# A change to a kernel

A Trainium2 kernel in Tile. Each change is traced through the code before it is run; then its result is given, and at the end why.

## The inputs

From the reference program:

~~~python
D_MODEL = 1024
BATCH = 1
SEQ = 1024
DEPTH = 1
EXPAND = 2
D_MIX = EXPAND * D_MODEL
D_SSD = D_MIX // 2
D_MLA = D_MIX - D_SSD
SSD_HEAD_DIM = 64
SSD_HEADS = D_SSD // SSD_HEAD_DIM
SSD_GROUPS = 2
SSD_HPG = SSD_HEADS // SSD_GROUPS
SSD_STATE = 128
CONV_WIDTH = 4
CHUNK = 128
MLA_HEADS = 8
QK_NOPE = 64
QK_ROPE = 32
QK_DIM = QK_NOPE + QK_ROPE
V_HEAD = D_MLA // MLA_HEADS
Q_LORA = 384
KV_LORA = 256
ROPE_THETA = 10000.0
Q_BLOCK = 128
D_FF = 2816
N_MOD = 9
EPS = 1e-6
D_CONV = D_SSD + 2 * SSD_GROUPS * SSD_STATE
IN_WIDTHS = (D_SSD, D_SSD, SSD_GROUPS * SSD_STATE, SSD_GROUPS * SSD_STATE,
             SSD_HEADS, Q_LORA, KV_LORA, QK_ROPE)
D_IN_PROJ = sum(IN_WIDTHS)
IN_SPLITS = tuple(int(v) for v in np.cumsum(IN_WIDTHS)[:-1])
kernel_name = "hymba_ssd_mla_macaron_adaln"
~~~

The reference program's inputs, by name, type and shape:

~~~text
x: float32 [1, 1024, 1024]
c: float32 [1, 1024]
positions: int32 [1, 1024]
w_ada: float32 [1, 1024, 9216]
b_ada: float32 [1, 9216]
norm_ffn1: float32 [1, 1024]
ffn1_w_gate: float32 [1, 1024, 2816]
ffn1_w_up: float32 [1, 1024, 2816]
ffn1_w_down: float32 [1, 2816, 1024]
norm_mix: float32 [1, 1024]
w_in: float32 [1, 1024, 3248]
conv_w: float32 [1, 4, 1536]
conv_b: float32 [1, 1536]
dt_bias: float32 [1, 16]
a_log: float32 [1, 16]
d_skip: float32 [1, 16]
ssd_norm_w: float32 [1, 1024]
q_norm_w: float32 [1, 384]
w_uq: float32 [1, 384, 768]
kv_norm_w: float32 [1, 256]
w_ukv: float32 [1, 256, 1536]
mla_norm_w: float32 [1, 1024]
w_out: float32 [1, 2048, 1024]
norm_ffn2: float32 [1, 1024]
ffn2_w_gate: float32 [1, 1024, 2816]
ffn2_w_up: float32 [1, 1024, 2816]
ffn2_w_down: float32 [1, 2816, 1024]
norm_final: float32 [1024]
~~~

## The kernel

This version passes the check below. Parts that the changes do not touch are left out, as marked.

~~~python
import itertools
import math
from contextlib import ExitStack, nullcontext
import numpy as np
import concourse.bass as bass
import concourse.tile as tile
from concourse import bacc, mybir
from concourse.bass_utils import run_bass_kernel_spmd
F32 = mybir.dt.float32
F32R = mybir.dt.float32r
I32 = mybir.dt.int32
AF = mybir.ActivationFunctionType
# ... lines 13 to 16 left out
P = 128
S = 1024
D = 1024
KT = 8
# ... lines 21 to 45 left out
NSIDE = [0, 0, 3, 3, 3, 3, 3, 2]
WOP = 4
NOUT = 4
NWAIT = (2, 3)
LWAIT = 2
NADD = 5
NSUM = 1
# ... lines 53 to 59 stand in the diff
TWO_PI = 2.0 * math.pi
def _wrapped(n):
    from decimal import Decimal, getcontext
    getcontext().prec = 60
    pi = Decimal("3.14159265358979323846264338327950288419716939937510582097494")
    two = 2 * pi
# ... lines 66 to 69 left out
def _dec_pieces(r, bits, n=3):
    from decimal import Decimal
    out = []
    for i in range(n - 1):
        f = float(r)
        if f == 0.0:
            out.append(0.0)
# ... lines 77 to 80 left out
        out.append(float(p))
        r = r - Decimal(p)
    out.append(float(np.float32(float(r))))
    return out
def _two_pi_pieces():
    from decimal import Decimal
    return _dec_pieces(2 * Decimal("3.14159265358979323846264338327950288419716939937510582097494"), 12)
class Layer:
    def __init__(self, ctx, tc, io):
        self.ctx, self.tc, self.nc, self.io = ctx, tc, tc.nc, io
        nc = self.nc
        pool = lambda name, bufs, **k: ctx.enter_context(tc.tile_pool(name=name, bufs=bufs, **k))
        self.const = pool("const", 1)
# ... lines 94 to 100 stand in the diff
        self.dram = pool("dram", 1, space=DRAM)
        self.mmp = pool("mmp", 2, space=PSUM)
        self.dnp = pool("dnp", 4, space=PSUM)
        self.kc = self.const.tile([P, NCONST], F32, name="kc")
        self.kv = self.const.tile([P, NV], F32, name="kv")
        nc.sync.dma_start(out=self.kv, in_=io["vecs"])
# ... lines 107 to 114 left out
    def open_weights(self, nraw, nsplit, size, blocks=False, first=False):
        if self.wctx is not None:
# ... lines 117 to 119 left out
        self.wts = self.wctx.enter_context(self.tc.tile_pool(name="wts", bufs=1, side="right", reuse_waits="tile"))
        self.wraw, self.wsplit, self.wsize, self.blocks, self.nparts = nraw, nsplit, size, blocks, 0
        raw, split = ("raw", F32, nraw, size), (("whi", F32R, nsplit, size), ("wlo", F32R, nsplit, size))
# ... lines 123 to 126 left out
        for name, dt, bufs, n in tags:
            self.wts.tile([P, n], dt, name=name, bufs=bufs)
    def open_down(self):
# ... lines 130 to 132 left out
        self.wts = self.wctx.enter_context(self.tc.tile_pool(name="wts", bufs=1, side="right", reuse_waits="tile"))
        self.wsplit, self.wsize, self.blocks = 3, 512, False
        for name, dt, bufs in (("r22", F32, 4), ("r11", F32, 4), ("r12", F32, 4), ("r21", F32, 4), ("wlo", F32R, 3), ("whi", F32R, 3)):
            self.wts.tile([P, 512], dt, name=name, bufs=bufs)
    def raw(self, src, shape):
        n = int(np.prod(shape))
        t = self.wts.tile([P, self.wsize], F32, name="raw", bufs=self.wraw)[:, :n]
        v = t if len(shape) == 1 else t.rearrange("p (a b) -> p a b", b=shape[1])
        self.nc.sync.dma_start(out=v, in_=src)
        return v
    def split(self, src, shape):
        return self.parts(self.raw(src, shape), shape)
    def parts(self, r, shape, engine=None, tag=None):
        nc = self.nc
        n = int(np.prod(shape))
        if self.blocks and tag is None:
            self.nparts += 1
        if self.blocks and tag is None and self.nparts % 4 == 0:
            hi, lo = [self.wts.tile([P, self.wsize], F32, name="comb", bufs=2).bitcast(F32R)[:, :n] for _ in range(2)]
        elif tag == "3":
            hi, lo = [self.wts.tile([P, 512], F32R, name=x, bufs=1)[:, :n] for x in ("whi3", "wlo3")]
        else:
            hi = self.wts.tile([P, self.wsize], F32R, name="whi", bufs=self.wsplit)[:, :n]
            lo = self.wts.tile([P, self.wsize], F32R, name="wlo", bufs=self.wsplit)[:, :n]
        if len(shape) > 1:
            hi = hi.rearrange("p (a b) -> p a b", b=shape[1])
            lo = lo.rearrange("p (a b) -> p a b", b=shape[1])
        self.made = nc.scalar.copy(out=hi, in_=r)
        (engine or nc.vector).tensor_tensor(out=lo, in0=r, in1=hi.bitcast(F32), op=ALU.subtract)
        return hi, lo
    def mm3(self, out, lhs, rhs, first=True, last=True, skip=False):
        nc = self.nc
        n = len(lhs)
        for i in range(n):
# ... lines 167 to 169 left out
            nc.tensor.matmul(out=out, lhsT=al, rhs=bh, start=False, stop=last and i == n - 1, skip_group_check=skip)
    def mm_k(self, out, w, h, ks):
        self.mm3(out, [self.krows(w)[k] for k in ks], [self.krows(h)[k] for k in ks], first=ks[0] == 0, last=ks[-1] == KT - 1)
# ... lines 173 to 190 left out
    def ada_use(self, m, col, n, ps):
# ... lines 192 to 199 left out
        elif kind == 2:
# ... lines 201 to 208 left out
    def ada_half(self, m, half, tp):
        src = self.io["w_ada"].rearrange("(p j) n -> p j n", j=8)
        acc = self.tmp.tile([P, 512], F32, name="t")
        for jj in range(4):
            n0 = m * 1024 + half * 512
            r = self.raw(src[:, 2 * jj:2 * jj + 2, n0:n0 + 512], (2, 512))
# ... lines 215 to 221 left out
    def ada_vec(self, m, tp):
        for half in range(2):
            yield from self.ada_half(m, half, tp)
    def rms(self, parts, n, tp, out, w=512, summed=False, slow=False):
# ... lines 226 to 228 left out
        for x in () if summed else parts:
            sq = self.tmp.tile([P, 512], F32, name="t")[:, 0:w]
            self.squared = nc.scalar.activation(out=sq, in_=x, func=AF.Square)
            if acc is None:
                acc = sq
            else:
                nc.vector.tensor_tensor(out=acc, in0=acc, in1=sq, op=ALU.add)
# ... lines 236 to 249 left out
        out.append(self.across(dg, w))
        yield
    def diagonals(self, r, nt):
# ... lines 253 to 256 left out
        nc.vector.tensor_tensor(out=rl, in0=r, in1=rh.bitcast(F32), op=ALU.subtract)
        out = []
        for x in (rh.bitcast(F32), rl):
# ... lines 260 to 262 left out
            out.append(d)
        return out
    def across(self, dg, w):
        pb = self.bank()[:, 0:w]
        for i, d in enumerate(dg):
            self.nc.tensor.matmul(out=pb, lhsT=self.ones_r, rhs=d, start=i == 0, stop=i == 1)
        rb = self.tmp.tile([P, 512], F32, name="rs", bufs=2)[:, 0:w]
        self.nc.scalar.copy(out=rb, in_=pb)
        return rb
    def rsqrt(self, total, n, nt):
# ... lines 273 to 278 left out
        for _ in range(3):
# ... lines 280 to 286 left out
    def norm_split(self, x, r, scale, shift, hi, lo, tp, engine=None):
# ... lines 288 to 290 left out
        if shift is None:
            nc.scalar.copy(out=hi, in_=t)
            nc.vector.tensor_tensor(out=lo, in0=t, in1=hi.bitcast(F32), op=ALU.subtract)
        else:
            nc.scalar.activation(out=hi, in_=t, func=AF.Identity, bias=shift)
            if engine is not None:
                nc.scalar.activation(out=t, in_=t, func=AF.Identity, bias=shift)
                return engine.tensor_tensor(out=lo, in0=t, in1=hi.bitcast(F32), op=ALU.subtract)
            return nc.vector.scalar_tensor_tensor(out=lo, in0=t, scalar=shift, in1=hi.bitcast(F32), op0=ALU.add, op1=ALU.subtract)
    def ada_norm(self, xT, b, hh, hT, tp, spread=(), order=None, make=None, scale=False):
        out = []
        yield from self.rms([self.cols(xT, j, hh * 512, 512) for j in order or range(KT)], D, tp, out, slow=order is not None)
        if make is not None:
            hT.append(make())
        if scale:
            self.r1 = out[0]
            return
        for j in range(KT):
            self.ada_tile(xT, b, hh, j, out[0], hT, tp, self.nc.gpsimd if j in spread else None)
            if j % 2:
                yield
    def ada_tile(self, xT, b, hh, j, r, hT, tp, engine=None):
        return self.norm_split(self.cols(xT, j, hh * 512, 512), r, self.scl[:, 8 * b + j:8 * b + j + 1],
                        self.mod[:, 24 * b + j:24 * b + j + 1], hT[hh][0][:, j], hT[hh][1][:, j], tp, engine)
    def big(self, hh):
        hi = self.main.tile([P, KT, 512], F32R, name=f"bh{hh}")
        lo = self.main.tile([P, KT, 512], F32R, name=f"bl{hh}")
        return hi, lo
    def krows(self, pair, c=slice(None)):
        return [(pair[0][:, k, c], pair[1][:, k, c]) for k in range(pair[0].shape[1])]
    def cols(self, xT, j, c0, n):
        if isinstance(xT, list):
            return xT[c0 // 512][:, j, c0 % 512:c0 % 512 + n]
        return xT[:, j, c0:c0 + n]
    def second_half(self, x, r, b, hT, s2, rest, tp):
        nc = self.nc
        f = lambda x: x.bitcast(F32)
        (h0, l0), (h1, l1) = hT
# ... lines 329 to 336 left out
        for j in order:
# ... lines 338 to 340 left out
            nc.vector.tensor_tensor(out=l1[:, j], in0=t[j], in1=f(h1[:, j]), op=ALU.subtract)
        yield None
        def whole(j):
            u[j] = self.tmp.tile([P, 512], F32, name="t")
            tt(u[j], f(h0[:, j]), f(l0[:, j]), ALU.add)
        def tt(o, x, y, op):
            return nc.vector.tensor_tensor(out=o, in0=x, in1=y, op=op)
        def split(src, dst, j):
            nc.scalar.copy(out=dst[0][:, j], in_=src)
            self.made = tt(dst[1][:, j], src, f(dst[0][:, j]), ALU.subtract)
        for j in range(4):
            whole(j)
            tt(t[j + 4], t[j], t[j + 4], ALU.add)
            tt(t[j], u[j], t[j], ALU.subtract)
            tt(u[j], t[j + 4], u[j], ALU.subtract)
            split(u[j], s2, j)
            split(t[j + 4], s1, j)
        for j in range(4):
            split(t[j], s3, j)
            whole(j + 4)
            tt(u[j + 4], u[j + 4], u[j], ALU.subtract)
            split(u[j + 4], s4, j)
        half = lambda p, i: (p[0][:, 4 * i:4 * i + 4], p[1][:, 4 * i:4 * i + 4])
        yield {1: half(hT[0], 0), 2: half(hT[0], 1), 3: s4, 4: half(hT[1], 1), 5: s1, 6: s2, 7: s3}
    def weight_blocks(self, w, t):
        nc = self.nc
        r1 = self.raw(w[t], (8, P))
        r2 = self.raw(w[t + 1], (8, P))
        ta, tb = [self.wts.tile([P, 1024], F32, name="comb", bufs=2).rearrange("p (a b) -> p a b", b=P) for _ in range(2)]
        b11, b21, b12, b22 = r1[:, 0:4], r1[:, 4:8], r2[:, 0:4], r2[:, 4:8]
        tt = lambda o, x, y, op: nc.vector.tensor_tensor(out=o, in0=x, in1=y, op=op)
        tt(tb[:, 0:4], b22, b12, ALU.subtract)
        tt(ta[:, 0:4], tb[:, 0:4], b11, ALU.add)
        tt(ta[:, 4:8], b12, b11, ALU.subtract)
        tt(tb[:, 4:8], b21, ta[:, 0:4], ALU.subtract)
        out = {}
        def get(n):
            if n not in out:
                src, names = next(x for x in ((r1, (1, 2)), (ta, (6, 5)), (tb, (7, 4)), (b22, (3,))) if n in x[1])
                hi, lo = self.parts(src, (4 * len(names), P), tag="3" if n == 3 else "")
                for i, m in enumerate(names):
                    out[m] = [(hi[:, 4 * i + k], lo[:, 4 * i + k]) for k in range(4)]
            return out[n]
        return get
    def seven(self, A, B, new):
        nc = self.nc
        res = {}
        ps = {}
        def product(n, out, first):
            self.mm3(out, B(n), self.krows(A[n]), first=first, skip=not first)
        def add(sb, bank):
            nc.vector.tensor_tensor(out=sb, in0=sb, in1=bank, op=ALU.add)
        def kept():
# ... lines 394 to 433 stand in the diff
            with self.tc.tile_pool(name=f"ffn{b}", bufs=5, reuse_waits="tile") as tp:
                self.gate_up(hT, ab, wg, wu, bp, tp, side, begin, ws, [lambda n=n: block(0, n) for n in early[0]],
                             [lambda n=n: block(0, n) for n in early[1]])
            self.open_down()
            with self.tc.tile_pool(name=f"down{b}", bufs=1, reuse_waits="tile") as dp:
                return self.down(A, lambda c, n: block(c, n, dp), xd, wd, b, side2(dp), mid, quarters)
    def gate_up(self, hT, ab, wg, wu, bp, tp, side, begin, ws, early, early2):
        nc = self.nc
        pending = []
        def blocks_out():
            while True:
                for _ in range(2):
                    if pending:
                        pending.pop(0)()
                yield
        def tt(o, x, y, op):
            nc.vector.tensor_tensor(out=o, in0=x, in1=y, op=op)
        def put(n, x, p):
            def go():
                hi = tp.tile([P, 512], F32R, name="gh", bufs=5)
                nc.scalar.copy(out=hi, in_=x)
                lo = x.bitcast(F32R)
                tt(lo, x, hi.bitcast(F32), ALU.subtract)
                c, k = divmod(p, 4)
                for i, y in enumerate((hi, lo)):
                    nc.gpsimd.dma_start(out=ab[c][n - 1, :, k, i], in_=y)
            pending.append(go)
        def made(a, k, p):
            new = lambda: tp.tile([P, 512], F32, name="g", bufs=NG)
            if k == (0, 1):
                s1, s2 = new(), new()
                a["s2"] = s2
                tt(s1, a[0, 1], a[1, 1], ALU.add)
                tt(s2, s1, a[0, 0], ALU.subtract)
                tt(a[0, 1], a[0, 0], a[0, 1], ALU.subtract)
                for n, x in ((1, a[0, 0]), (4, a[1, 1]), (5, s1), (7, a[0, 1])):
                    put(n, x, p)
            if k == (1, 0):
                s4 = new()
                tt(s4, a[1, 0], a["s2"], ALU.subtract)
                for n, x in ((2, a[1, 0]), (6, a["s2"]), (3, s4)):
                    put(n, x, p)
        def load(t):
            ws[t] = self.pair(wg, wu, t)
        def gateup_mm(ps, t, hh, i, ks=range(KT)):
            self.mm_k(ps[i], ws[t][i], hT[hh], ks)
        first = {}
        def act(ps, t, hh):
            a = first[t, hh] = tp.tile([P, 512], F32, name="g", bufs=NG)
            nc.scalar.activation(out=a, in_=ps[0], func=AF.Silu)
            tt(a, a, ps[1], ALU.mult)
        def gateup(t, hh):
            ps = [None]
            def g():
                m = self.mm()
                ps[0] = [m[:, 0], m[:, 1]]
                gateup_mm(ps[0], t, hh, 0)
            def u():
                gateup_mm(ps[0], t, hh, 1)
                act(ps[0], t, hh)
# ... lines 494 to 499 stand in the diff
                o = res[k]
# ... lines 501 to 537 stand in the diff
        for f in early2:
            f()
        self.weave(held[1:], [side, out])
        while pending:
            next(out)
        self.weave([], [side], drain=True)
    def down(self, A, block, xd, wd, b, side, mid, quarters):
        nc = self.nc
        x = self.main.tile([P, KT, S], F32, name="x32")
        xT = [x[:, :, 0:512], x[:, :, 512:1024]]
        R, X, V, kept = {}, {}, {}, {}
        tt = lambda o, x, y, op: nc.vector.tensor_tensor(out=o, in0=x, in1=y, op=op)
        last = len(CHUNKS) - 1
        use = {1: (0, 0), 2: (0, 0), 6: (1, 0), 5: (1, 1), 3: (1, 0), 7: (1, 1), 4: (0, 1)}
        src = {1: "r11", 2: "r21", 5: "r11", 3: "r22", 7: "r12", 4: "r21"}
        def weights(c, name):
            n = CHUNKS[c]
            k0 = 8 * c + (n if name[1] == "2" else 0)
            for p in range(4):
                t = self.wts.tile([P, 512], F32, name=name, bufs=4)[:, 0:n * P].rearrange("p (a b) -> p a b", b=P)
                nc.sync.dma_start(out=t, in_=wd[2 * p + (name[2] == "2"), :, k0:k0 + n])
                R[c, name, p] = t
        def residual():
            tiles = [(o, hh) for hh in range(2) for o in range(KT)]
            for o, hh in tiles:
                t = self.tmp.tile([P, 512], F32, name="rs", bufs=2)
                nc.sync.dma_start(out=t, in_=xd[:, o, hh * 512:hh * 512 + 512])
                ready.append((t, o, hh))
                if len(ready) == 2:
                    yield
                    add(*ready.pop(0))
# ... lines 569 to 574 stand in the diff
                tt(xT[hh][:, o], xT[hh][:, o], t, ALU.add)
        def unit(c, n, p, c0=0, w=512):
            def go():
                r = lambda name: R[c, name, p]
                if n == 6:
                    ta, tb = [self.tmp.tile([P, 512], F32, name="t")[:, 0:CHUNKS[c] * P].rearrange("p (a b) -> p a b", b=P) for _ in range(2)]
                    tt(ta, r("r22"), r("r12"), ALU.subtract)
                    tt(tb, ta, r("r11"), ALU.add)
                    tt(r("r11"), r("r12"), r("r11"), ALU.subtract)
                    tt(r("r21"), r("r21"), tb, ALU.subtract)
                    nc.scalar.copy(out=r("r12"), in_=ta)
# ... lines 586 to 599 stand in the diff
                ps = (V if n in (2, 5, 3) else X)[p][:, cs]
                first = n in (1, 2, 5)
                self.mm3(ps, self.krows((hi, lo)), [(h[:, cs], l[:, cs]) for h, l in A[n]], first=first, skip=not first)
                i, hh = use[n]
                o = 2 * p + i
                xs = xT[hh][:, o, cs]
                gate = self.gat[:, 8 * b + o:8 * b + o + 1]
                if c == 0 and n in (1, 6, 5, 4):
                    nc.scalar.activation(out=xs, in_=ps, func=AF.Copy, scale=gate)
                else:
                    self.evicted = nc.vector.scalar_tensor_tensor(out=xs, in0=ps, scalar=gate, in1=xs, op0=ALU.mult, op1=ALU.add)
            return go
        for n in (1, 2, 6):
            if n not in A:
                block(0, n)
            for name in {1: ("r11",), 2: ("r21",), 6: ("r12", "r22")}[n]:
                weights(0, name)
        for n in (5, 3, 7, 4):
            if n not in A:
                block(0, n)
        then = {5: "r11", 3: "r22", 7: "r12", 4: "r21"}
        for c in range(last + 1):
            for n in (1, 2, 6, 5, 3, 7, 4):
                if n == 1:
                    for p in range(4):
                        X[p] = self.dn()
                if n == 2:
                    for p in (0, 2):
                        m = self.mm()
# ... lines 629 to 635 stand in the diff
                        weights(c + 1, then[n])
            if c == 0:
                self.weave([], [side], drain=True)
                side = residual()
            if c == 1:
                self.weave([], [side], drain=True)
                side = None
        self.wide_banks, self.free_banks = True, []
        gens = [mid(xT)]
# ... lines 645 to 657 stand in the diff
            self.weave([], gens, drain=True)
            while True:
                done = [next(g, self) for g in tail]
                if done == [self, self]:
                    break
        self.wide_banks = False
        return xT
    def weave(self, units, gens=(), drain=False):
        for u in units:
            u()
            for g in gens:
                if g is not None:
                    next(g, None)
        if drain:
            for g in gens:
                if g is not None:
                    for _ in g:
                        pass
    def paced(self, gen, steps):
        for n in steps:
            for _ in range(n):
                next(gen, None)
            yield
        yield from gen
    def rope_tables(self, rp):
# ... lines 683 to 685 left out
        long = self.tmp.tile([P, 512], F32, name="rs", bufs=2).rearrange("p (a b) -> p a b", b=P)
# ... lines 687 to 693 left out
        def ts(i, s1, o1, s2=None, o2=None, o=None):
            o = new() if o is None else o
            if o2 is None:
                nc.vector.tensor_scalar(out=o, in0=i, scalar1=s1, scalar2=None, op0=o1)
            else:
                nc.vector.tensor_scalar(out=o, in0=i, scalar1=s1, scalar2=s2, op0=o1, op1=o2)
            return o
        def fma(i, s, j, o=None):
            o = new() if o is None else o
            nc.vector.scalar_tensor_tensor(out=o, in0=i, scalar=float(s), in1=j, op0=ALU.mult, op1=ALU.add)
            return o
        def rnd(i, unit):
            m = 1.5 * 2.0 ** 23 * unit
# ... lines 707 to 753 left out
    def load_rope(self, t, row, engine=None):
        for k, i in enumerate((0, 0, 1, 2)):
# ... lines 756 to 758 left out
    def run(self):
        nc, tc, io = self.nc, self.tc, self.io
        xT = self.main.tile([P, KT, S], F32, name="x32")
# ... lines 762 to 765 left out
        ws = {}
        hT = [self.big(0)]
        with tc.tile_pool(name="start", bufs=2, reuse_waits="tile") as st:
            p0, r1 = self.startup(xT, hT, st, ws)
        hT.append(self.big(1))
        self.hT = []
# ... lines 772 to 778 stand in the diff
        x3_d = self.dram.tile([P, KT, S], F32, name="x3_d")
# ... lines 780 to 786 stand in the diff
                 self.first_tiles2(xT, hT, x3_d), lambda xT: self.finish(xT, 0, 512, None), quarters, {}, homes, ((1, 2), (6, 5)))
    def startup(self, xT, hT, st, ws):
        nc, io = self.nc, self.io
        src = io["w_ada"].rearrange("(p j) n -> p j n", j=8)
        raws, accs = {}, {}
        def load(q):
            raws[q] = st.tile([P, 2, 8, 256], F32, name="ada0") if q < 2 else self.main.tile([P, 2, 8, 256], F32, name=("bh1", "bl1")[q - 2])
            for m in range(2):
                nc.sync.dma_start(out=raws[q][:, m], in_=src[:, :, m * 1024 + q * 256:m * 1024 + q * 256 + 256])
# ... lines 796 to 827 left out
        def features(q):
            ts = []
            for j in (2 * q, 2 * q + 1):
                t = self.tmp.tile([P, 512], F32, name="t")
                nc.vector.scalar_tensor_tensor(out=t, in0=xT[:, j, 0:512], scalar=self.scl[:, j:j + 1], in1=r0[0], op0=ALU.mult, op1=ALU.mult)
                nc.scalar.activation(out=hT[0][0][:, j], in_=t, func=AF.Identity, bias=self.mod[:, j:j + 1])
                ts.append((j, t))
            def rest():
                for j, t in ts:
                    nc.vector.scalar_tensor_tensor(out=hT[0][1][:, j], in0=t, scalar=self.mod[:, j:j + 1], in1=hT[0][0][:, j].bitcast(F32),
                                                   op0=ALU.add, op1=ALU.subtract)
# ... lines 839 to 842 left out
        ws[0] = [self.raw(io[n][0], (8, P)) for n in ("wg1", "wu1")]
        ws[1] = [self.raw(io[n][1], (8, P)) for n in ("wg1", "wu1")]
# ... lines 845 to 848 left out
        r0, r1 = [], []
        p = [self.mm(), self.mm()]
        def products(q, part, tis=TIS):
            for t, i in tis:
                for k in (2 * q, 2 * q + 1):
                    for w in ws[t][i] if part == 0 else ws[t][i][:1]:
                        nc.tensor.matmul(out=p[t][:, i], lhsT=w[:, k], rhs=hT[0][part][:, k], start=k == 0 and part == 0 and w is ws[t][i][0],
                                         stop=k == 7 and part == 1)
        def split(t, i):
            ws[t][i] = self.parts(ws[t][i], (8, P), nc.gpsimd)
        def squares(sq, js):
            for j in js:
                nc.scalar.activation(out=sq[:, j], in_=xT[:, j, 512:1024], func=AF.Square)
        with self.tc.manual_schedule(engines={nc.vector.engine, nc.gpsimd.engine, nc.scalar.engine, nc.tensor.engine}):
            n0 = self.rms([xT[:, j, 0:512] for j in range(KT)], D, st, r0)
            for _ in range(3):
                next(n0)
            sh = shift_mm(0)
            next(sh)
            split(0, 0)
            for _ in range(3):
                next(n0)
            for t, i in ((0, 1), (1, 0), (1, 1)):
                split(t, i)
            ps = next(sh)
# ... lines 874 to 876 left out
            for q in range(4):
# ... lines 878 to 882 left out
                if q == 1:
                    shift(3)
                    sq = raws[0].rearrange("p m j n -> p (m j n)").rearrange("p (j n) -> p j n", n=512)
                if q == 2:
                    squares(sq, range(8))
                    for j in range(1, NADD):
                        nc.gpsimd.tensor_tensor(out=sq[:, 0], in0=sq[:, 0], in1=sq[:, j], op=ALU.add)
                if q == 3:
                    for j in range(NADD + 1, 8):
                        nc.vector.tensor_tensor(out=sq[:, NADD], in0=sq[:, NADD], in1=sq[:, j], op=ALU.add)
# ... lines 893 to 901 left out
            for j in (0, NADD):
                for t in range(4):
                    nc.tensor.matmul(out=ps[:, 0:4], lhsT=sq[:, j, t * P:(t + 1) * P], rhs=self.kc[:, C_SEL + 4 * t:C_SEL + 4 * t + 4],
# ... lines 905 to 907 left out
            r1.append(self.across(self.diagonals(self.rsqrt(ps[:, 0:4], D, 4), 4), 512))
        return p, r1
    def first_tiles(self, xT, hT, p0, r1):
        nc = self.nc
        def rest():
            t = self.main.tile([P, KT, S], F32R, name="x32")
            return [(t[:, 4 * i:4 * i + 4, 0:512], t[:, 4 * i:4 * i + 4, 512:1024]) for i in range(2)]
        def go(load, gateup_mm, act, gateup, bp, tp):
            s2 = bp.tile([P, KT, 512], F32R, name="s2")
            blocks = self.second_half(xT, r1[0], 0, hT, (s2[:, 0:4], s2[:, 4:8]), rest, tp)
            next(blocks)
            for t in range(2):
                act([p0[t][:, 0], p0[t][:, 1]], t, 0)
            p = [[self.dn(), self.dn()] for _ in range(2)]
            for k in range(4):
                for t in range(2):
                    for i in range(2):
                        gateup_mm(p[t], t, 1, i, (k, k + 4))
            for t in range(2):
                act(p[t], t, 1)
            return next(blocks)
        return go
    def first_tiles2(self, xT, hT, x_d):
        def rest():
            t = [self.main.tile([P, KT, 512], F32R, name=n) for n in ("bh1", "bl1")]
            return [(x[:, 0:4], x[:, 4:8]) for x in t]
        def go(load, gateup_mm, act, gateup, bp, tp):
            load(0)
            load(1)
            s2 = bp.tile([P, KT, 512], F32R, name="s2")
            for hh in range(2):
                self.nc.gpsimd.dma_start(out=x_d[:, :, hh * 512:hh * 512 + 512], in_=xT[hh])
            self.weave(gateup(0, 0) + gateup(1, 0), [self.norm1, self.norm1], drain=True)
            blocks = self.second_half(xT, self.r1, 2, hT, (s2[:, 0:4], s2[:, 4:8]), rest, tp)
            next(blocks)
# ... lines 943 to 959 stand in the diff
                    if j in scaled:
                        nc.gpsimd.tensor_tensor(out=x, in0=x, in1=r, op=ALU.mult)
                    else:
                        nc.vector.scalar_tensor_tensor(out=x, in0=x, scalar=self.kv[:, V_NF + i:V_NF + i + 1], in1=r, op0=ALU.mult, op1=ALU.mult)
            x = xT[c0 // 512][:, j:j + 2, c0 % 512:c0 % 512 + w]
            (nc.scalar if j in scaled else nc.sync).dma_start(out=self.io["out"][:, j:j + 2, c0:c0 + w], in_=x)
            yield
# ... lines 967 to 975 stand in the diff
        def sums(js):
            for j in js:
                for t in range(2):
                    nc.tensor.matmul(out=ps, lhsT=sq[:, j, t * P:(t + 1) * P], rhs=self.kc[:, C_SEL + 4 * t:C_SEL + 4 * t + 2],
                                     start=j == 0 and t == 0, stop=j == KT - 1 and t == 1)
        for j in range(0, KT, 2):
            for i in (j, j + 1):
                nc.scalar.activation(out=sq[:, i], in_=self.cols(xT, i, c0, 256), func=AF.Square)
            if j:
                sums((j - 2, j - 1))
            yield
        sums((KT - 2, KT - 1))
        for j in scaled:
            for i in (j, j + 1):
                x = self.cols(xT, i, c0, 256)
# ... lines 991 to 996 left out
        self.tailed[c0] = self.spread.ins
        rb = self.across(dg, 256)
        yield
        yield from self.write(xT, c0, 256, rb, scaled, c0 + 256 if c0 + 256 < S else None)
    def mixer(self, norm_h1):
        nc, tc, io = self.nc, self.tc, self.io
        hT, x_d = self.hT, self.x_d
# ... lines 1004 to 1012 left out
        xs = self.main.tile([P, KT, S], F32, name="x32")
        halves = [slice(0, 512), slice(512, 1024)]
        def proj(i):
            w = self.split(win[i], (8, P))
            ps = self.mm()
            for hh in range(2):
                self.mm3(ps[:, hh], self.krows(w), self.krows(hT[hh]))
# ... lines 1020 to 1026 left out
            nc.scalar.activation(out=st, in_=ps, func=AF.Silu)
            nc.scalar.dma_start(out=z_d[j, :, halves[hh]], in_=st)
        with tc.tile_pool(name="conv", bufs=2, reuse_waits="tile") as cp:
            cs = cp.tile([P, S], F32, name="cs", bufs=1)
            self.load_rope(cs, 64, nc.sync)
            kr = cp.tile([32, S], F32, name="kr", bufs=1)
# ... lines 1033 to 1038 stand in the diff
                c = halves[hh]
                pss = [None] * 3
                def unit(i, hh=hh, pss=pss):
                    def go():
                        pss[i] = self.dn()
                        if i == 2 and hh == 0:
                            with tc.issue_after(self.squared.ins):
                                ws.append(self.parts(rw[2], (8, P), nc.gpsimd if 14 in WPOOL else None))
                        self.mm3(pss[i], self.krows(ws[i])[0:4], self.krows(hT[hh])[0:4], last=False)
                    def go2():
                        self.mm3(pss[i], self.krows(ws[i])[4:8], self.krows(hT[hh])[4:8], first=False)
                    return [go, go2]
                self.weave([u for us in zip(unit(0), unit(1), unit(2)) for u in us], [self.paced(norm_h1, NORM1)] if hh == 0 else [], drain=True)
# ... lines 1052 to 1071 left out
            side = self.chain(self.ada_vec(7, None), self.ada_vec(6, None))
            for i, dst in [(8 + 2 * i + g, t[:, g]) for g in range(2) for i, t in enumerate((BT, CT))] + [(j, xs[:, j]) for j in range(8)]:
                conv(i, dst)
                for _ in range(2):
                    next(side, None)
            for _ in side:
                pass
        rp_ctx = ExitStack()
        with tc.tile_pool(name="ssd", bufs=4, reuse_waits="tile") as sp:
# ... lines 1081 to 1083 left out
            def post(hh):
# ... lines 1085 to 1087 left out
                def sums(g):
# ... lines 1089 to 1091 left out
                for j in range(KT):
                    if j == 6:
                        ps = self.dn()
                        sums(0)
# ... lines 1096 to 1099 left out
                    if j % 4 == 0:
                        accs.append(sp.tile([P, 512], F32, name="sq", bufs=2))
                        nc.scalar.activation(out=accs[-1], in_=x, func=AF.Square)
                    else:
                        sq = self.tmp.tile([P, 512], F32, name="t")
                        nc.scalar.activation(out=sq, in_=x, func=AF.Square)
                        engine.tensor_tensor(out=accs[-1], in0=accs[-1], in1=sq, op=ALU.add)
                    yield
                yield
                sums(1)
                r = self.rsqrt(ps[:, 0:8], 512, 8)
                for _ in range(NWAIT[hh]):
                    yield
                dgs = []
                for g in range(2):
                    dgs.append(self.diagonals(r[:, 4 * g:4 * g + 4], 4))
# ... lines 1116 to 1126 left out
            def z_units(i):
                cur = {}
                def go(hh, q):
# ... lines 1130 to 1132 left out
                    self.mm3(cur["ps"][:, hh], self.krows(cur["w"])[ks], self.krows(hT[hh])[ks], first=q == 0, last=q == 1)
# ... lines 1134 to 1136 left out
            def latent_units(hh):
                cur = {}
                def go(i, q):
# ... lines 1140 to 1145 left out
                    self.mm3(ps, self.krows(cur["w"])[ks], self.krows(hT[hh])[ks], first=q == 0, last=q == 1)
                    if q == 1:
                        st = sp.tile([P, 512], F32, name="st", bufs=3)
                        nc.scalar.copy(out=st, in_=ps)
                        nc.scalar.dma_start(out=cl_d[i, :, halves[hh]], in_=st)
                return [lambda i=i, q=q: go(i, q) for i in range(5) for q in range(2)]
            def out_units(get, os, hh, pool, name, **kw):
                cur = {}
                def a(o):
                    w = get(o)
                    cur[o] = self.dn()
                    self.mm3(cur[o], self.krows(w)[0:4], self.krows(yT[hh])[0:4], last=False)
                def b(o):
                    ps = cur[o]
                    self.mm3(ps, self.krows(get(o))[4:8], self.krows(yT[hh])[4:8], first=False)
# ... lines 1161 to 1169 left out
            side = self.chain(post(0), split_y(0))
            side1 = self.chain(post(1), split_y(1))
            ahead(*steps[0])
            for n, st_ in enumerate(steps):
# ... lines 1174 to 1177 left out
                for _ in range(NFILL[n]):
# ... lines 1179 to 1181 left out
                if n >= 8:
                    for _ in range(NSIDE[n - 8]):
                        next(side, None)
                if n == 14:
                    for _ in range(4):
                        next(side1)
            for _ in side:
                pass
            side = side1
            self.weave(fill, [side])
            ws = {}
            def get(o):
                if o not in ws:
                    ws[o] = self.parts(self.raw(io["wo"][o], (8, P)), (8, P), nc.gpsimd if len(ws) < WOP else None)
                return ws[o]
            self.weave(out_units(get, range(NOUT), 0, sp, "st", bufs=3), [side], drain=True)
# ... lines 1198 to 1202 left out
        la = la_ctx.enter_context(tc.tile_pool(name="latent", bufs=4, reuse_waits="tile"))
        with tc.tile_pool(name="wo1", bufs=4, side="right", reuse_waits="tile") as op:
            ck, cq, prep = self.latents(ms, la, cl_d)
            self.weave(out_units(get, range(NOUT, KT), 0, op, "xt"), [prep])
            for o in range(5):
                del ws[o]
            u = out_units(get, (5, 6, 7, 0, 1, 2, 3, 4), 1, op, "xt")
            self.weave(u, [prep], drain=True)
        la_ctx.close()
        self.open_weights(2, 2, 512)
        y = [self.main.tile([P, KT, 512], F32, name=n) for n in ("bh1", "bl1")]
        rs = [[], []]
        yT = [None, None]
        def split_y2(hh, js, after=None):
            for j in js:
                with tc.issue_after(after) if after is not None else nullcontext():
                    nc.scalar.copy(out=yT[hh][0][:, j], in_=y[hh][:, j])
                nc.vector.tensor_tensor(out=yT[hh][1][:, j], in0=y[hh][:, j], in1=yT[hh][0][:, j].bitcast(F32), op=ALU.subtract)
                if j % 2:
                    yield
        def scales(hh):
            yield from self.rms([asum[hh]], 1024, None, rs[hh], summed=True)
        def wide():
            t = self.main.tile([P, KT, S], F32R, name="x32")
# ... lines 1227 to 1229 left out
        def after(n):
            if n == 24:
                yT[0] = wide()
            if 25 <= n < 30:
                for j in {25: (0, 1), 26: (2, 3), 27: (4, 5), 28: (6,), 29: (7,)}[n]:
                    for _ in split_y2(0, (j,)):
# ... lines 1236 to 1249 left out
        def extra(n):
            step = lambda: next(sc)
            unit = lambda o, q: lambda: first_unit(o, q)
# ... lines 1253 to 1259 left out
            xT = [self.main.tile([P, KT, 512], F32, name="bh1"), None]
        self.open_weights(4, 3, 1024, blocks=True)
        with tc.tile_pool(name="wo2", bufs=4, reuse_waits="tile") as op:
            ws = {}
# ... lines 1264 to 1298 left out
            self.weave(u[3:], [more], drain=True)
# ... lines 1300 to 1319 left out
    def ssd_scalars(self, dtr, sm, cp, ac_d, ea_d):
# ... lines 1321 to 1335 left out
        last = nc.scalar.activation(out=e, in_=nab, func=AF.Exp)
# ... lines 1337 to 1446 left out
    def latents(self, ms, la, cl_d):
# ... lines 1448 to 1453 left out
        def work():
            for dst, base, n, wcol in ((ck, 3, 2, V_KVN), (cq, 0, 3, V_QN)):
                parts, accs = [], []
                for hh in range(2):
                    for j in range(n):
# ... lines 1459 to 1461 left out
                        sq = la.tile([P, 512], F32, name="acc", bufs=2) if j == 0 else self.tmp.tile([P, 512], F32, name="t")
# ... lines 1463 to 1489 left out
        for c0 in range(0, 512, n):
# ... lines 1491 to 1498 left out
    def attention(self, ap, cq, ck, kr_d, y, asum, after, extra):
# ... lines 1500 to 1511 left out
            kf = ap.tile([P, S], F32, name="p3", bufs=2)
# ... lines 1513 to 1586 left out
        def mix(h, qp, Pt, V, between):
# ... lines 1588 to 1607 left out
            else:
                sq = self.tmp.tile([P, 512], F32, name="t")[:, 0:256]
# ... lines 1610 to 1613 left out
        items = [(h, qp) for h in range(8) for qp in range(4)]
# ... lines 1615 to 1627 left out
        V = self.big(0)
# ... lines 1629 to 1635 left out
        for n, (h, qp) in enumerate(items):
            if h == 4 and qp == 0:
                V = self.big(0)
# ... lines 1639 to 1686 left out
def kernel(**inputs):
# ... lines 1688 to 1690 left out
    for k, v in arrays.items():
        io[k] = nc.dram_tensor(k, v.shape, mybir.dt.from_np(v.dtype), kind="ExternalInput").ap()
    io["out"] = nc.dram_tensor("out", (P, KT, S), F32, kind="ExternalOutput").ap()
# ... lines 1694 to 1699 left out
~~~

## The check

Each version is built for the chip and then run in the instruction-level simulator with its race detector on. The run must end, and the outputs must be finite and agree with the reference within bounds. A version can fail by a data race, a semaphore race, a deadlock, NaN or inf, wrong values, a read of memory that it has not written, or a refusal by the build. The simulator fills memory that was never written with NaN and refuses most reads of bytes that still belong to an earlier tile. Tile gives a tile its slot at its first write; tiles of one tag take their slots in the order in which the code first writes them, while other ready work may be reordered; a deadlock over slots is found when the kernel is built.

## Change 1, to the kernel above

~~~diff
--- before.py
+++ after.py
@@ -53,7 +53,7 @@
 TIS = ((0, 0), (0, 1), (1, 0), (1, 1))
 SCALED = ((0, 2), (6,))
 NORM1 = (0, 0, 2, 2, 1, 1)
-WPOOL = (12, 13)
+WPOOL = ()
 SPREAD = ((), ())
 CHUNKS = (4, 4, 3)
 NG = 8
@@ -94,7 +94,6 @@
         self.wctx = None
         self.tailed = {}
         self.wide_banks, self.free_banks = False, []
-        self.all_split = None
         self.open_weights(4, 3, 1024, blocks=True)
         self.main = pool("main", 1)
         self.tmp = pool("tmp", 5)
@@ -394,40 +393,40 @@
             t = new()
             nc.scalar.copy(out=t, in_=ps["x"])
             return t
-        def u1():
+        def p1():
             m = self.mm()
             ps["x"], ps["v"] = m[:, 0], m[:, 1]
             product(1, ps["x"], True)
             res[0, 0] = kept()
-        def u2():
+        def p2():
             w = self.dn()
             product(2, w, True)
             add(res[0, 0], w)
-        def u3():
+        def p6():
             product(6, ps["x"], False)
             res[1, 0] = kept()
-        def u4():
+        def p5():
             product(5, ps["v"], True)
-        def u5():
+        def p7():
             product(7, ps["x"], False)
             res[1, 1] = kept()
             add(res[1, 1], ps["v"])
-        def u6():
+        def p4():
             product(4, ps["x"], False)
             res[0, 1] = ps["x"]
-        def u7():
+        def p3():
             product(3, ps["v"], False)
             add(res[1, 0], ps["v"])
-        return [u1, u2, u3, u4, u5, u6, u7], res
+        return {1: p1, 2: p2, 3: p3, 4: p4, 5: p5, 6: p6, 7: p7}, res
     def ffn(self, hT, xd, wg, wu, wd, b, side, side2, begin, mid, quarters, ws, homes, early):
         ab = [self.dram.tile([7, P, n, 2, 512], F32R, name=f"ab{b}{c}") for c, n in enumerate(CHUNKS)]
         A = {}
         with self.tc.tile_pool(name=f"lasting{b}", bufs=1, reuse_waits="tile") as bp:
             def block(c, n, dp=None):
-                if n is None:
-                    return bp.tile([P, KT, 512], F32R, name="s2")
                 name = homes[n]
                 t = (bp if name == "s2" else dp if name[0] == "d" else self.main).tile([P, KT, 512], F32R, name=name)
+                if c is None:
+                    return t
                 v = t.rearrange("p (k h) n -> p k h n", h=2)
                 self.nc.gpsimd.dma_start(out=v[:, 0:CHUNKS[c]], in_=ab[c][n - 1])
                 A[n] = [(v[:, k, 0], v[:, k, 1]) for k in range(CHUNKS[c])]
@@ -494,6 +493,7 @@
             return [g, u]
         A = begin(load, gateup_mm, act, gateup, bp, tp)
         sums = self.made.ins
+        after = {2: (0, 0), 7: (1, 1), 4: (0, 1), 3: (1, 0)}
         def gate_units(t):
             us, res = self.seven(A, self.weight_blocks(wg, t), lambda: tp.tile([P, 512], F32, name="g", bufs=NG))
             def silu(k):
@@ -501,37 +501,38 @@
                 if k == (0, 1):
                     res[k] = tp.tile([P, 512], F32, name="g", bufs=NG)
                 nc.scalar.activation(out=res[k], in_=o, func=AF.Silu)
-            after = {1: (0, 0), 4: (1, 1), 5: (0, 1), 6: (1, 0)}
-            return [lambda i=i, u=u: (u(), silu(after[i]) if i in after else None) for i, u in enumerate(us)], res
+            return {n: lambda n=n, u=u: (u(), silu(after[n]) if n in after else None) for n, u in us.items()}, res
         def up_units(t, g):
             us, res = self.seven(A, self.weight_blocks(wu, t), lambda: self.tmp.tile([P, 512], F32, name="t"))
             def mult(k):
                 tt(g[k], g[k], res[k], ALU.mult)
                 made(g, k, t // 2)
-            after = {1: (0, 0), 4: (1, 1), 5: (0, 1), 6: (1, 0)}
-            return [lambda i=i, u=u: (u(), mult(after[i]) if i in after else None) for i, u in enumerate(us)]
+            return {n: lambda n=n, u=u: (u(), mult(after[n]) if n in after else None) for n, u in us.items()}
+        def behind_sums():
+            while True:
+                with self.tc.issue_after(sums):
+                    next(out)
+                yield
         held = []
         out = blocks_out()
         with self.tc.issue_after(sums):
             for k in ((0, 1), (1, 0)):
                 made(first, k, 0)
-            while pending:
-                next(out)
         for t in range(2, NF, 2):
             g, res = gate_units(t)
             u = up_units(t, res)
             if t == 2:
-                self.weave(g[:2] + u[:2])
+                self.weave([g[1], g[2], u[1], u[2]], [behind_sums()])
                 if side is not None:
                     with self.tc.issue_after(sums):
                         for _ in range(15):
                             next(side, None)
-                self.weave(g[2:5] + u[2:3] + g[5:] + u[3:5], [side, out])
-                held = u[5:]
+                self.weave([g[6], u[6], g[5], u[5], g[7], u[7], g[4], g[3]], [side, out])
+                held = [u[4], u[3]]
                 continue
             for us in (g, u):
-                self.weave(us[:1] + held + us[1:5], [side, out])
-                held = us[5:]
+                self.weave([us[1], held[0], us[5], held[1], us[6], us[2], us[7]], [side, out])
+                held = [us[4], us[3]]
         for f in early:
             f()
         self.weave(held[:1], [side])
@@ -569,6 +570,14 @@
             yield
             add(*ready.pop(0))
             yield
+        def keep(n):
+            t = block(None, {7: 6, 4: 5}[n]).rearrange("p (q i) n -> p q i n", i=2)[:, :, :, 0:CHUNKS[last] * P]
+            for p in range(4):
+                hi, lo = kept[n, p] = [t[:, p, i].rearrange("p (a b) -> p a b", b=P) for i in range(2)]
+                r = R[last, src[n], p]
+                nc.scalar.copy(out=hi, in_=r)
+                tt(lo, r, hi.bitcast(F32), ALU.subtract)
+                yield
         ready = []
         def add(t, o, hh):
             with self.tc.issue_after(self.evicted.ins):
@@ -586,14 +595,6 @@
                     hi, lo = self.parts(tb, (CHUNKS[c], P))
                 elif (n, p) in kept:
                     hi, lo = kept[n, p]
-                elif w < 512:
-                    np_ = CHUNKS[c]
-                    if p == 0:
-                        kept[n] = self.main.tile([P, KT, 512], F32R, name="bl0") if n == 7 else block(None, None)
-                    t = kept[n].rearrange("p (q i) n -> p q i n", i=2)[:, p, :, 0:np_ * P].rearrange("p i (a b) -> p i a b", b=P)
-                    hi, lo = kept[n, p] = t[:, 0], t[:, 1]
-                    nc.scalar.copy(out=hi, in_=r(src[n]))
-                    self.last_lo = tt(lo, r(src[n]), hi.bitcast(F32), ALU.subtract)
                 else:
                     hi, lo = self.parts(r(src[n]), (CHUNKS[c], P))
                 cs = slice(c0, c0 + w)
@@ -629,7 +630,9 @@
                         V[p], V[p + 1] = m[:, 0], m[:, 1]
                 if c == last and n == 7:
                     break
-                self.weave([unit(c, n, p) for p in range(4)], [side])
+                if c == last and n in (5, 3):
+                    side = keep(7 if n == 5 else 4)
+                self.weave([unit(c, n, p) for p in ((0, 2, 1, 3) if n in (2, 5, 3) else range(4))], [side])
                 if c < last:
                     block(c + 1, n)
                     if n in then:
@@ -645,13 +648,14 @@
         next(gens[0])
         rest = lambda *a: [unit(last, n, p, *a) for n in (7, 4) for p in range(4)]
         if not quarters:
+            for _ in range(5):
+                next(gens[0])
             self.weave(rest(), gens, drain=True)
         else:
             tail = [quarters(xT, 512), quarters(xT, 768)]
             u = rest(0, 256)
             self.weave(u[:4], gens)
             self.weave(u[4:], gens + tail[:1])
-            self.all_split = self.last_lo.ins
             u = rest(256, 256)
             self.weave(u[:4], gens + tail[:1])
             self.weave(u[4:], gens + tail)
@@ -772,7 +776,7 @@
         none = lambda dp: None
         homes = {1: "bh0", 2: "bl0", 6: "s2", 5: "d1", 3: "d2", 7: "bh1", 4: "bl1"}
         xT = self.ffn(hT, io["xT"], io["wg1"], io["wu1"], io["wd1"], 0, self.chain(*[self.ada_vec(m, None) for m in (2, 4, 3, 5)]),
-                      self.rope_tables, self.first_tiles(xT, hT, p0, r1), lambda xT: self.to_mixer(xT, 0, None), None, ws, homes, ((1, 2, 6), ()))
+                      self.rope_tables, self.first_tiles(xT, hT, p0, r1), self.half_norm, None, ws, homes, ((1, 2, 6), ()))
         last = self.to_mixer(xT, 1, None)
         xT = self.mixer(last)
         hT = self.hT
@@ -780,7 +784,7 @@
         sq = []
         def quarters(xT, c0):
             if not sq:
-                sq.append(self.main.tile([P, KT, 512], F32, name="bh0"))
+                sq.append(self.main.tile([P, KT, 512], F32, name="bh1"))
             return self.finish_quarter(xT, c0, sq[0][:, :, c0 - 512:c0 - 256], SCALED[c0 // 256 - 2])
         homes = {1: "s2", 2: "bh1", 6: "bh0", 5: "bl0", 3: "bl1", 7: "d1", 4: "d2"}
         self.ffn(hT, x3_d, io["wg2"], io["wu2"], io["wd2"], 2, self.ada_vec(8, None), none,
@@ -943,17 +947,20 @@
             self.weave(gateup(0, 1) + gateup(1, 1))
             return next(blocks)
         return go
+    def half_norm(self, xT):
+        self.norm0 = self.to_mixer(xT, 0, None)
+        return itertools.islice(self.norm0, 8)
     def to_mixer(self, xT, hh, tp):
         c = slice(hh * 512, hh * 512 + 512)
         self.nc.gpsimd.dma_start(out=self.x_d[:, :, c], in_=xT[hh])
         self.hT.append(self.big(hh))
         yield from self.ada_norm(xT, 1, hh, self.hT, tp, spread=SPREAD[hh])
-    def write(self, xT, c0, w, r, scaled=(), behind=None, after=None):
+    def write(self, xT, c0, w, r, scaled=(), behind=None):
         nc = self.nc
         for j in sorted(range(0, KT, 2), key=lambda j: behind is not None and j not in scaled):
             while behind is not None and j not in scaled and behind not in self.tailed:
                 yield
-            after = self.tailed.get(behind, after)
+            after = self.tailed.get(behind)
             with self.tc.issue_after(after) if after is not None and j not in scaled else nullcontext():
                 for i in (j, j + 1):
                     x = self.cols(xT, i, c0, w)
@@ -967,9 +974,7 @@
     def finish(self, xT, c0, w, tp):
         r = []
         yield from self.rms([self.cols(xT, j, c0, w) for j in range(KT)], D, tp, r, w=w)
-        while self.all_split is None:
-            yield
-        yield from self.write(xT, c0, w, r[0], after=self.all_split)
+        yield from self.write(xT, c0, w, r[0])
     def finish_quarter(self, xT, c0, sq, scaled):
         nc = self.nc
         ps = self.bank()[:, 0:2]
@@ -1033,6 +1038,8 @@
             dtr = cp.tile([16, S], F32, name="dtr", bufs=1)
             rw = [self.raw(win[i], (8, P)) for i in (12, 13, 14)]
             ws = [self.parts(rw[i], (8, P), nc.gpsimd if i + 12 in WPOOL else None) for i in range(2)]
+            for _ in self.norm0:
+                pass
             with tc.issue_after(self.made.ins):
                 next(norm_h1)
             for hh in range(2):
~~~

### Trace

1. The hunks, in order.
 - `WPOOL` becomes empty: the subtract for `lo` of tiles 12 and 13 moves from GpSimd to Vector.
 - `self.all_split` is removed from `__init__`, from the quarter path and from `finish`.
 - `seven` returns a dict of products keyed by number. Banks: `m[:,0]`, `m[:,1]` and one `dn`.
 - `block(None, n)` returns a bare tile under `homes[n]`.
 - `gate_units`, `up_units` and the weave lists use the new keys and a new order.
 - `behind_sums` drains `pending` during t == 2.
 - `keep(n)` fills `kept[n, p]` ahead of the tail; the old `w < 512` branch goes.
 - The V units run in order 0, 2, 1, 3.
 - `mid` of the first ffn becomes `half_norm`, with five extra `next` calls; the mixer drains `norm0`.
 - `sq` of the quarters moves from `bh0` to `bh1`.
 - `write` loses its `after` argument.

2. Product order. `p1` opens x with first=True, then `p6`, `p7`, `p4` add to x. `p5` opens v with first=True, then `p3` adds.
 - Gate at t == 2 runs 1, 2, 6, 5, 7, 4, 3. `res[0,0]` = P1 copy + P2. `res[1,0]` is the copy of P1+P6. At 7, x = P1+P6+P7, kept as `res[1,1]`, then + v = P5. At 4, x = P1+P6+P7+P4. At 3, v = P5+P3, added to `res[1,0]`.
 - The old sequence was u1..u7 = 1, 2, 6, 5, 7, 4, 3, the same, and `after` maps 2, 7, 4, 3 as the old indices 1, 4, 5, 6 did.
 - The new steady order is 1, held 4, 5, held 3, 6, 2, 7. `p2` needs only `res[0,0]` from 1. `p6` after `p5` touches another bank. `p7` needs x after 6 and v after 5. Every need is met.

3. Banks in the steady loop. `mmp` has 2 bufs of a pair each, on the evidence of `m[:,0]`, `m[:,1]`; `dnp` has 4.
 - Gate `p1` takes a pair while the held 4 and 3 of the previous up still use the other. The next `p1`, in up, needs the pair of the previous up, whose 4 and 3 were issued in the gate's list.
 - At t == 2: gate takes pair 1, up takes pair 2, and gate's 4 and 3 run in that list. Up's are held. At t = 4 gate `p1` reuses pair 1, whose readers (`silu` for (0,1), `add` in p3) are all issued. No slot cycle.

4. Liveness of `res` and `g`. Up's `new` uses `tmp` tag `t`, 5 bufs. In one up: kept at 1, at 6, at 7, so 3 tiles. While up's 4 and 3 are held, `res[1,0]` stays live, one tile, into the next gate.
 - Order of up's multiplies: 2 gives (0,0), 7 gives (1,1), then held 4 gives (0,1), 3 gives (1,0). `made` for (0,1) needs `a[0,0]`, `a[1,1]`, `a[0,1]`: all multiplied by then. `a["s2"]` is set at (0,1) before (1,0).
 - Could weight work starve? `get(n)` builds pairs (1,2), (6,5), (7,4), (3). In the new order 1, 5, 6, 2, 7, then 4 and 3 held, the first needs are (1,2), (6,5), then (7,4).

5. Weight slots, `blocks=True`: `whi`/`wlo` 3 each, `comb` 2 slots. `nparts` counts: per call to `parts` without tag 3. `tag=""` is not None, so `self.blocks and tag is None` does not count it. Block splits use `whi`/`wlo`, three per tile pair.
 - `comb`: `ta`, `tb` per `weight_blocks`. At t == 2 `gate_units` and `up_units` are both called before any product, and each call writes `ta`, `tb` at once through `weight_blocks`. So up's `ta` write waits until gate's `ta` is last read, in `get(6)` at gate p6. Gate's `tb` is read in `get(7)`, which is at gate p7.
 - Do the waits close on Vector? Vector is in order only if the scheduler keeps it; Tile lets other ready work be reordered, while first writes of a tag stay in order. Up p1 needs only `r1`, not `ta`. Up `u[6]` needs up's `ta`, which follows up's `tb` write, because `tt(tb...)` comes first and `ta[:,0:4]` reads it. The ring order is gate ta/tb, up tb/ta, by first write.

6. Test this ring. Gate first-writes `tb`, slot A, then `ta`, slot B. Up `tb` wants a slot: A frees after gate `get(7)`, B after gate `get(6)` splits. Gate `get(7)` takes a `whi` slot. The `whi` order in code at t == 2: gate(1,2), up(1,2), gate(6,5), up(6,5), gate(7,4), up(7,4).
 - Up(6,5) is first written before gate(7,4) in code order, and it reads up's `ta`. Up's `ta` needs both comb slots: up `tb` takes B, freed by gate(6,5), but up `ta` needs A, freed only after gate(7,4) has read gate's `tb`. Gate(7,4) must first write its `whi` after up(6,5) writes its own. That is a circle: up(6,5) → up `ta` → release of gate `tb` → gate(7,4) split → `whi` order after up(6,5).

7. Compare with the old order: `g[:2]+u[:2]` = g1, g2, u1, u2; `g[2:5]` = g6, g5, g7; then `u[2:3]` = u6; then `g[5:]` = g4, g3; then u5, u7. There gate(7,4) split comes at g7, before u6, so gate's `tb` was released before up(6,5). The new list is `[g[6], u[6], g[5], u[5], g[7], ...]`, and it puts u6 before g7. The old placement of u6 right after g7 matches the limit of two `comb` slots.

8. Could more slots break it? `weight_blocks` asks `bufs=2` for `comb`, and the left-out lines of `open_weights` declare the tags; the calls name two. A slot is one [P,1024] tile. `tb` of the gate is not only read by (7,4): `tt(tb[:,4:8], b21, ta...)` too, but (7,4) is the last reader. Nothing else releases it. The `whi` ring has 3 slots: the order of first writes, not their number, holds gate(7,4) behind up(6,5).

9. The rest briefly.
 - `keep(7)` asks for `homes[6]`, i.e. `bh0`, and `keep(4)` for `homes[5]`, `bl0`, in ffn 2. `A[6]` and `A[5]` of the last chunk have been consumed once units 6 and 5 are issued. In ffn 1 `homes[6]` is `s2` and `homes[5]` is `d1`.
 - `keep` writes hi and lo for all of [p, i, 0:384] before `unit` reads them, given drained side steps: four weave units give four steps.
 - `sq` in `bh1` replaces `A[2]`, used already.
 - `half_norm` takes 8 steps of the generator, and the mixer drains what is left.
 - `behind_sums` calls `next(out)`, defined later but before it runs.

10. Forecast. The arithmetic and the tail hold up. The t == 2 list orders u6 ahead of g7 while two `comb` slots and the ordered `whi` tag make each wait for the other. This is met on every schedule when the kernel is built, so a slot deadlock is the expected first failure.

Verdict before the run: it deadlocks (chance of passing: 14 in 100).

### Result

The version deadlocked.

~~~text
DeadlockException: Deadlock detected!
Tile whi3_1191 (needed by I-1193, InstTensorCopy from kernel.py::159) is waiting for a slot of tag 'whi3' (without tag= or offset=, a tile's tag is its name) of pool 'wts' (bufs=1); all of that tag's slots are held by whi3_1068.
Tile rs_4636 (needed by I-4637, InstDMACopy from kernel.py::565) is waiting for a slot of tag 'rs' (without tag= or offset=, a tile's tag is its name) of pool 'tmp' (bufs=2); all of that tag's slots are held by rs_3992, rs_4634.
Tile comb_768 (needed by I-772, InstTensorTensor from kernel.py::370) is waiting for a slot of tag 'comb' (without tag= or offset=, a tile's tag is its name) of pool 'wts' (bufs=2); all of that tag's slots are held by comb_759, comb_769.
Tile raw_1090 (needed by I-1091, InstDMACopy from kernel.py::140) is waiting for a slot of tag 'raw' (without tag= or offset=, a tile's tag is its name) of pool 'wts' (bufs=4); all of that tag's slots are held by raw_1064, raw_1086, raw_764, raw_766.
If the tiles on a line above must be live at the same time, raise bufs= for their tag or give some of them another tag.
  line 1701, in kernel: with tile.TileContext(nc) as tc:
~~~

## Trying a fix

Steps 5 to 7 found this fault. `comb_768`, wanted by I-772 at line 370, is up's `ta`; holders `comb_759` and `comb_769` are gate's and up's `tb`. Gate's split (7,4), its last reader, must follow up's (6,5) in the `whi` order, so `g[7]` must precede `u[6]`.

~~~diff
--- before.py
+++ after.py
@@ -528,5 +528,5 @@
                         for _ in range(15):
                             next(side, None)
-                self.weave([g[6], u[6], g[5], u[5], g[7], u[7], g[4], g[3]], [side, out])
+                self.weave([g[6], g[5], g[7], u[6], u[5], u[7], g[4], g[3]], [side, out])
                 held = [u[4], u[3]]
                 continue
~~~

Gate's (6,5) and (7,4) splits now precede up's (6,5), so both old `comb` tiles can be released. The three `whi` slots then pass on after g2, u2 and g5, all issued earlier. At later t each gate list issues its product 7 before up's list begins. Unit and side-step counts stay the same. The remaining risk is a fault hidden so far in `keep`, `half_norm` or the quarter tail; those orders appear sound on the printed lines. Chance of passing: 77 in 100.

The patched version passed the check.

The run confirms that moving `g[7]` before `u[6]` ends the deadlock, and that nothing hidden behind it, `keep`, `half_norm` and the quarter tail included, fails the check; the patched version was not run on a chip. The fault is cured. The patch gives up the change's alternation of gate and up products in that list at t == 2: three gate products run before `u[6]`. No other printed place needs the same mending.

## Why change 1 failed

The check's rule that tiles of one tag are first written in code order decides the case: no ready gate split may overtake an up split in `whi`. With `weight_blocks` called for both sets up front, the first set's last read of its `comb` tiles must come before the second set needs both slots. Before the change, `g[2:5]` stood ahead of `u[2:3]` and kept that order; later trips keep it by running the gate list first.

On a chip. The build stops while the instructions are being ordered, so no program exists and nothing reaches a chip.

The trace in hindsight. Step 6 decided it, and step 7 named what had kept the old order safe.

Step 5 is incomplete in "up's `ta` write waits until gate's `ta` is last read": that wait comes through up's `tb`, which takes that slot and which up's `ta` reads, while the slot for up's `ta` itself must come from gate's `tb`. Step 6 has this right. Step 5's "per call to `parts` without tag 3" is false: the code counts only `tag is None`, as its next sentence shows. Its ring order "gate ta/tb" is false by first write: gate writes `tb` first, as step 6 says. Step 8 is false in naming `tt(tb[:,4:8], b21, ta...)` as a reader of `tb`: that line writes `tb`, and the line that reads it is `tt(ta[:, 0:4], tb[:, 0:4], b11, ALU.add)`; (7,4) is still the last reader.

Step 3 rests on the left-out `mm` and `dn`. The patched version keeps the steady loop of step 3 and the tail of step 9, so neither failed the check.

To carry over. When units from two weight sets are interleaved, write out the first-write order of each shared tag and the last reader of each staging tile. If both sets are staged up front in a two-slot tag and their splits share another tag, check that the first set's last split of a staging tile precedes any split of the second set that needs both staging tiles.
